# A change to a kernel

A Trainium2 kernel in raw Bass. Each change is traced through the code before it is run; then its result is given, and at the end why.

## The inputs

From the reference program:

~~~python
D_MODEL = 1024
BATCH = 1
SEQ = 256
DEPTH = 2
GRID_W = 64
CTX_LEN = 256
HEAD_DIM = 64
Q_BLOCK = 128
ROPE_THETA = 10000.0
EPS = 1e-6
M_INIT = -1e30
M_HEADS = 4
M_HEAD_DIM = 128
M_WIDTH = M_HEADS * M_HEAD_DIM
M_CHUNK = 128
CONV_K = 3
G_HEADS = 8
G_KV_HEADS = 2
W_HEADS = 8
W_KV_HEADS = 2
WINDOW = 128
N_HEADS = 8
NB_ROWS = 8
NB_COLS = 16
N_BRANCH = 4
BRANCH_WIDTH = 512
N_EXPERTS = 32
N_GROUPS = 4
EXPERTS_PER_GROUP = N_EXPERTS // N_GROUPS
TOP_K = 2
D_EXPERT = 512
MOE_BLOCK = 128
PROJ_WIDTHS = (M_WIDTH, M_WIDTH, M_WIDTH, M_WIDTH, 4 * M_HEADS,
               G_HEADS * HEAD_DIM, G_KV_HEADS * HEAD_DIM, G_KV_HEADS * HEAD_DIM,
               W_HEADS * HEAD_DIM, W_KV_HEADS * HEAD_DIM, W_KV_HEADS * HEAD_DIM,
               N_HEADS * HEAD_DIM, N_HEADS * HEAD_DIM, N_HEADS * HEAD_DIM,
               N_BRANCH * D_MODEL)
N_PROJ = sum(PROJ_WIDTHS)
kernel_name = 'hybrid_mlstm_gqa_swa_natten_moe_dit_block'
_drawn_inputs = setup_inputs
def setup_inputs(seed: int = 0) -> dict:
    key = jax.random.key(seed)
    ks = jax.random.split(key, 32)
    f32 = jnp.float32
    L, D = DEPTH, D_MODEL
    def nrm(k, shape, scale):
        return jax.random.normal(k, shape, f32) * scale
    gate_base = jnp.array([-1.0, 3.0], f32).reshape(1, 1, 2, 1)
    return {
        'x': nrm(ks[0], (BATCH, SEQ, D), 1.0),
        'c': nrm(ks[1], (BATCH, D), 1.0),
        'ctx': nrm(ks[2], (BATCH, CTX_LEN, D), 1.0),
        'c_ctx': nrm(ks[3], (D,), 1.0),
        'w_mod': nrm(ks[4], (L, D, 6 * D), 0.5 * D ** -0.5),
        'b_mod': nrm(ks[5], (L, 6 * D), 0.02),
        'norm1_g': 1.0 + nrm(ks[6], (L, D), 0.05),
        'norm2_g': 1.0 + nrm(ks[7], (L, D), 0.05),
        'w_in': nrm(ks[8], (L, D, N_PROJ), D ** -0.5),
        'm_conv_w': nrm(ks[9], (L, CONV_K, 2 * M_WIDTH), CONV_K ** -0.5),
        'm_conv_b': nrm(ks[10], (L, 2 * M_WIDTH), 0.02),
        'm_gate_b': gate_base + nrm(ks[11], (L, 2, 2, M_HEADS), 0.2),
        'm_norm_g': 1.0 + nrm(ks[12], (L, M_WIDTH), 0.05),
        'g_qnorm': 1.0 + nrm(ks[13], (L, HEAD_DIM), 0.05),
        'g_knorm': 1.0 + nrm(ks[14], (L, HEAD_DIM), 0.05),
        'w_sink': nrm(ks[15], (L, W_HEADS), 0.5),
        'n_rel_bias': nrm(ks[16], (L, N_HEADS, 2 * NB_ROWS - 1, 2 * NB_COLS - 1), 0.5),
        'w_branch': nrm(ks[17], (L, N_BRANCH, BRANCH_WIDTH, D), BRANCH_WIDTH ** -0.5),
        'w_out': nrm(ks[18], (L, D, D), D ** -0.5),
        'w_router': nrm(ks[19], (D, N_EXPERTS), D ** -0.5),
        'router_bias': nrm(ks[20], (N_EXPERTS,), 0.01),
        'e_gate': nrm(ks[21], (L, N_EXPERTS, D, D_EXPERT), D ** -0.5),
        'e_up': nrm(ks[22], (L, N_EXPERTS, D, D_EXPERT), D ** -0.5),
        'e_down': nrm(ks[23], (L, N_EXPERTS, D_EXPERT, D), D_EXPERT ** -0.5),
        'final_g': 1.0 + nrm(ks[24], (D,), 0.05),
    }
def setup_inputs(seed=0):
    import zlib
    import numpy as np
    out = dict(_drawn_inputs(seed))
    spreads = {}
    factors = {'m_conv_b': 12.215,
     'g_qnorm': 3.029,
     'g_knorm': 2.696,
     'w_sink': 30.399,
     'n_rel_bias': 3.141}
    for name, (base, spread) in spreads.items():
        noise = np.random.default_rng([zlib.crc32(name.encode()), seed]).standard_normal(out[name].shape)
        drawn = base * np.exp(spread * noise) if base else spread * noise
        out[name] = __import__('jax').numpy.asarray(drawn.astype(out[name].dtype))
    for name, factor in factors.items():
        out[name] = (out[name] * factor).astype(out[name].dtype)
    return out
~~~

## The kernel

This version passes the check below. Parts that the changes do not touch are left out, as marked.

~~~python
from contextlib import ExitStack
import numpy as np
import concourse.bass as bass
from concourse import mybir
F32 = mybir.dt.float32
I32 = mybir.dt.int32
U32 = mybir.dt.uint32
ALU = mybir.AluOpType
ACT = mybir.ActivationFunctionType
AX = mybir.AxisListType
P = 128
D = 1024
# ... lines 13 to 20 left out
KT_D = D // P
# ... lines 22 to 196 left out
def hybrid_moe_kernel(nc, ins, out):
# ... lines 198 to 200 left out
    with ctx:
# ... lines 202 to 210 left out
        craw = sb("craw", [P, 2, KT_D])
        csil = sb("csil", [P, 2, KT_D])
# ... lines 213 to 300 left out
        ss = small[:, 0:4]
# ... lines 302 to 317 left out
        ready_table = sb("ready_table", [P, 1])
# ... lines 319 to 332 left out
        c_loaded = sem("c_loaded")
        x_tile = [sem(f"x_tile{t}") for t in range(4)]
        x_var = sem("x_var")
        x_std = sem("x_std")
# ... lines 337 to 349 left out
        csil_ready = sem("csil_ready")
# ... lines 351 to 360 left out
        var_ready = sem("var_ready")
# ... lines 362 to 571 left out
        def _(sp):
            sp.dma_start(craw[:, 0, :], ins["c"]).then_inc(c_loaded, 16)
            sp.dma_start(craw[:, 1, :], ins["c_ctx"]).then_inc(c_loaded, 16)
            for l in range(L):
                for at, (dst, src, wait, arrived) in enumerate(blocks[l]):
# ... lines 577 to 582 left out
                    if (l, at) == (0, 3):
                        for t in range(4):
                            for h, name in enumerate(("x", "ctx")):
                                sp.dma_start(X[h * HALF:h * HALF + HALF, t, :],
                                             ins[name][0, t * HALF:t * HALF + HALF, :]).then_inc(x_tile[t], 16)
# ... lines 588 to 773 left out
                        put(2 * i + j, j)
                fetch(EXPERTS - 1, 1)
                for e in range(EXPERTS - 4, EXPERTS):
                    put(e, e % 2)
                step.n = base + EXPERTS - 4
                pool.wait_ge(cnt_ready, l + 1)
                most = pool.value_load(cnt_i[0:1, l, EXPERTS:EXPERTS + 1], min_val=0, max_val=TOK)
                for j in range(2):
                    pool.wait_ge(ys_stored[j], stored_before(l + 1))
                def fetch_outputs(rows_):
                    if l < L - 1:
                        for t in range(4):
                            for k in range(2):
                                at = dest_i[:, l, 4 * k + t:4 * k + t + 1].bitcast(U32)
                                dst = (XE, YS)[k][:, t, :] if t < 2 else YG[:, 2 * (t - 2) + k, :]
                                pool.indirect_dma_start(dst, None, rows_, bass.IndirectOffsetOnAxis(at, 0)).then_inc(yg_full[t], 16)
                        return
                    pool.wait_ge(both_halves, 1)
                    for u in range(2):
                        for k in range(2):
                            at = dest2[:, 2 * k + u:2 * k + u + 1].bitcast(U32)
                            pool.indirect_dma_start((XE, YS)[k][:, u, :], None, rows_,
                                                    bass.IndirectOffsetOnAxis(at, 0)).then_inc(yg_full[u], 16)
                pool.wait_ge(dest_ready, l + 1)
                with pool.If(most > cap):
                    pool.wait_ge(slots_cleared, 16 * sum(N_BLK))
                    for k in range(2):
                        for t in range(4):
                            pool.indirect_dma_start(
                                slot_dram[l], bass.IndirectOffsetOnAxis(dest_i[0:PN, l, 4 * k + t:4 * k + t + 1].bitcast(U32), 0),
                                tokid[0:PN, 4 * l + t:4 * l + t + 1], None).then_inc(slots_written[l], 16)
                    pool.wait_ge(slots_written[l], 128)
                    pool.memset(XE[:, 0, :], 0.0).then_inc(ov_zero[l], 1)
                    pool.wait_ge(ov_zero[l], 1)
                    n_rows = (N_BLK[l] - 1) * cap * EXPERTS // P
                    pool.dma_start(ys_dram[l][cap * EXPERTS:, :].rearrange("(a p) d -> p a d", p=P),
                                   XE[:, 0:1, :].to_broadcast([P, n_rows, D])).then_inc(ov_cleared[l], 16)
                    pool.wait_ge(ov_cleared[l], 16)
                    with pool.Fori(1, N_BLK[l]) as b:
                        with pool.Fori(0, EXPERTS) as e:
                            have = pool.value_load(cnt_i[0:1, l, bass.ds(e, 1)], min_val=0, max_val=TOK)
                            with pool.If(have > b * cap):
                                n = pool.snap(n_ov, min_val=0, max_val=4096)
                                row = b * (cap * EXPERTS) + e
                                slots = slot_dram[l].rearrange("(r e) o -> r (e o)", e=EXPERTS)
                                pool.dma_start(idx[0:cap, 0:1], slots[bass.ds(b * cap, cap), bass.ds(e, 1)],
                                               allow_slow_non_contiguous=True).then_inc(ovi, 16)
                                wait_alone(pool, (ovi, 16 * n + 16))
                                pool.indirect_dma_start(XE[0:cap, 0, :], None, h2_dram[l],
                                                        bass.IndirectOffsetOnAxis(idx[0:cap, 0:1].bitcast(U32), 0),
                                                        bounds_check=4 * PN - 1, oob_is_err=False).then_inc(ovx, 16)
                                for c, w in enumerate(("e_gate", "e_up", "e_down")):
                                    if c == 2:
                                        wait_alone(pool, (ov_g, n + 1))
                                    dst = (OVA, OVB, OVA)[c].rearrange("p (k n) -> p k n", k=8 if c < 2 else 4)
                                    order = "a (p k) n -> p (a k) n" if c < 2 or TILED[l] else "a (k p) n -> p (a k) n"
                                    src = ins[w][l, bass.ds(e, 1)].rearrange(order, p=P)
                                    pool.dma_start(dst, src).then_inc(ov_w[c], 16)
                                wait_alone(pool, (ov_yd, n + 1))
                                ysv = ys_dram[l].rearrange("(r e) d -> r e d", e=EXPERTS)
                                for hf in range(2):
                                    part = YS[0:cap, 0:1, hf * 512:hf * 512 + 512]
                                    pool.dma_start(ysv[bass.ds(b * cap, cap), bass.ds(e, 1), hf * 512:hf * 512 + 512],
                                                   part).then_inc(ov_st, 16)
                                pool.wait_ge(ov_st, 32 * n + 32)
                                pool.reg_add(n_ov, n_ov, 1)
                    fetch_outputs(ys_dram[l])
                with pool.Else():
                    fetch_outputs(ys_dram[l][0:cap * EXPERTS, :])
        @block.scalar
        def _(act):
            step = Steps(act, act_step)
            n_ov = act.alloc_register("act_overflows")
            act.reg_mov(n_ov, 0)
            def evac(g, dst, src, func=ACT.Copy, scale=1.0):
                bank = dense_wait(act, g)
                act.activation(dst, src(bank), func, scale=scale).then_inc(dense_free[g % N_DENSE], 1)
            def scale_first(l, t):
                y0, _, w0, _ = fetched(l, t)
                act.wait_ge(yg_full[t], 32 * (l + 1))
# ... lines 854 to 859 stand in the diff
                NQ = qt * P
                def part_evac(n):
                    evac(G[l, "mod_p", n], PART[n % 2], lambda b: b[:, :])
                def mod_evac(n):
                    at = 512 * MOD_ORDER[n]
                    evac(G[l, "mod_a", n], MODA[:, at:at + 512], lambda b: b[:, :])
                def square(t):
# ... lines 867 to 872 stand in the diff
                part_evac(2)
                if l:
                    scale_first(l - 1, 0)
                mod_evac(1)
# ... lines 877 to 885 stand in the diff
                    scale_first(l - 1, 3)
                    square(1)
                    square(2)
                    square(3)
# ... lines 890 to 901 stand in the diff
                        dst = HT[:, 4 * hf:4 * hf + 4, :].rearrange("p k (s t c) -> p k s t c", s=2, t=4)[:, :, :, t, :]
                        evac(G[l, "ht", 2 * t + hf], dst,
                             lambda b: b[:, :].rearrange("p (k s c) -> p k s c", k=4, s=2))
                for n, (T_, cols) in enumerate([(QT[:, j, 0:NQ], j) for j in range(4)] + [(KT[:, j, :], j) for j in range(4)]):
                    act.wait_ge(conv_ready, 8 * l + n + 1)
                    act.activation(T_, T_, ACT.Silu).then_inc(act_evac, 1)
                evac(G[l, "mif_parts", 0], IF_PARTS, lambda b: b[:, :])
                for t in range(4):
                    evac(G[l, "mv", t], V[:, t, :], lambda b: b[:, :])
                if l == 0:
                    act.wait_ge(par_loaded, N_PAR)
                act.wait_ge(fabs_ready, l + 1)
                step(act.activation(fe, fabs, ACT.Exp, scale=-1.0))
                act.activation(fe, fe, ACT.Ln, bias=1.0).then_inc(fln_ready, 1)
                def pt_evac(a, w):
                    act.wait_ge(pt_full, a + 1)
                    dst = A_PT[:, a % 2, :]
                    if a >= 2:
                        act.wait_ge(o_full, a - 1)
                    act.activation(dst[:, 0:w], ps[6 + a % 2][:, 0:w], ACT.Copy).then_inc(pt_ready[a % 2], 1)
                for t in range(qt):
                    evac(G[l, "mo", t], SGO[:, t, :], lambda b: b[:, :], ACT.Tanh, scale=0.5)
                def spread_evac(h):
                    if h >= 2:
                        act.wait_ge(cb_used, MH * l + h - 1)
                    for d in range(2):
                        g = G[l, "cb", 2 * h + d]
                        evac(g, CBS[:, h % 2, d, :], lambda b: b[:, :])
                        act.wait_ge(dense_free[g % N_DENSE], (g // N_DENSE + 1))
                    act.sem_inc(cb_ready, 1)
                def out_transposed(b):
                    for t in range(qt):
                        evac(G[l, "ot" + b, t], OT[b][:, :, t * P:t * P + P],
                             lambda b_: b_[:, :].rearrange("p (k c) -> p k c", k=4))
                def operands_transposed(b):
                    for t in range(qt):
                        evac(G[l, "qt" + b, t], SET[b]["QT"][:, :, t * P:t * P + P],
                             lambda b_: b_[:, :].rearrange("p (k c) -> p k c", k=4))
                    evac(G[l, "kt" + b, 0], SET[b]["KT1"], lambda b_: b_[:, :])
                def fill(b, i):
                    for k in due(l, b, i):
                        name, j = fill_groups(l, b)[k]
                        g = G[l, name, j]
                        if name[:4] == "gate":
                            if b != "A":
                                act.wait_ge(mg_done, 32 * l + 8 * (STAGES.index(b) - 1) + j + 1)
                            evac(g, SG[:, j, 0:NQ], lambda b_: b_[:, 0:NQ], ACT.Tanh, scale=0.5)
                        elif name == "nq":
                            evac(g, SET["D"]["QT"][:, j, 0:NQ], lambda b_: b_[:, 0:NQ])
                        elif name == "nk":
                            evac(g, SET["D"]["KT"][:, j, :], lambda b_: b_[:, :])
                        elif name == "nv":
                            evac(g, SET["D"]["V"][:, j, :], lambda b_: b_[:, :])
                        elif name in ("gq", "wq"):
                            evac(g, SET["BC"[name == "wq"]]["QN"][j].rearrange("p (j s c) -> p j s c", j=4, s=2),
                                 lambda b_: b_[:, :].rearrange("p (s j c) -> p j s c", s=2, j=4))
                        elif name in ("gkv", "wkv"):
                            evac(g, SET["BC"[name == "wkv"]]["KV"][:, j, :], lambda b_: b_[:, 0:256])
                a0, todo = ITEMS[l, "A"]
                spread_evac(0)
                for i in range(stage_steps(l, "A")):
                    if i < len(todo):
                        h, q = todo[i]
                        lat = q < 2
                        own = 0 if lat else 256
                        act.wait_ge(mx_ready, a0 + i + 1)
                        for d in range(2):
                            act.activation(DW[:, i % 2, d, own:own + 256], DW[:, i % 2, d, own:own + 256], ACT.Exp,
                                           bias=mx[:, i % 2, d, 3:4])
                            if lat:
                                act.activation(DW[:, i % 2, d, 256:512], CBS[:, h % 2, d, 256:512], ACT.Exp,
                                               bias=mx[:, i % 2, d, 3:4])
                            last = act.activation(guard[:, i % 2, d:d + 1], bb[:, q, 4 * d + h:4 * d + h + 1], ACT.Exp,
                                                  bias=mx[:, i % 2, d, 3:4], scale=-1.0)
                        last.then_inc(w_ready, 1)
                    if 1 <= i <= len(todo):
                        pt_evac(a0 + i - 1, 512 if todo[i - 1][1] < 2 else 256)
                    if i < len(todo) and spread_head(l, i) is not None:
                        spread_evac(spread_head(l, i))
                    if i == stage_steps(l, "A") - 1:
                        act.wait_ge(hss_ready, l + 1)
                        act.activation(hss[:, 0:4 * qt], hss[:, 0:4 * qt], ACT.Sqrt).then_inc(hstd_ready, 1)
                    fill("A", i)
                def attention(b, sqrt_at=None):
# ... lines 986 to 994 left out
                    def exponentials(i):
# ... lines 996 to 1001 left out
                        for hf in range(2):
                            last = act.activation(PB[:, hf, 0:512 - lo], SP_[:, hf, lo:512], ACT.Exp, bias=nms[:, at + hf:at + hf + 1],
                                                  scale=0.125, accum_out=rsum[:, at + hf:at + hf + 1])
                        last.then_inc(pair_exp, 1)
                    for i in range(n + 1):
# ... lines 1007 to 1010 left out
                        if i == sqrt_at:
                            act.wait_ge(bss_ready, l + 1)
                            act.activation(bss, bss, ACT.Sqrt).then_inc(bstd_ready, 1)
# ... lines 1014 to 1021 left out
                def deviation(t):
                    n = 4 * l + t + 1
                    act.wait_ge(x_mid, n)
                    act.activation(H2[0:PN, t, :], X[0:PN, t, :], ACT.Square,
                                   accum_out=ss[0:PN, t:t + 1]).then_inc(h2_sum_ready, 1)
                    act.wait_ge(h2_var_ready, n)
                    act.activation(ss[0:PN, t:t + 1], ss[0:PN, t:t + 1], ACT.Sqrt).then_inc(h2_std_ready, 1)
# ... lines 1029 to 1043 left out
                act.activation(ready_table[:, :], ones[:, 0:1], ACT.Sigmoid)
# ... lines 1045 to 1075 left out
            for u in range(2):
                act.wait_ge(x_done, 4 * (L - 1) + u + 1)
                act.activation(HTOK[:, u, :], X[:, u, :], ACT.Square, accum_out=ss[:, u:u + 1]).then_inc(ss_ready, 1)
                act.wait_ge(var_ready, L + u + 1)
                act.activation(ss[:, u:u + 1], ss[:, u:u + 1], ACT.Sqrt).then_inc(std_ready, 1)
        @block.tensor
        def _(pe):
            emitted = [0]
            def dense(g, mms):
                assert g == emitted[0], (g, emitted)
                emitted[0] += 1
                if g >= N_DENSE:
                    pe.wait_ge(dense_free[g % N_DENSE], g // N_DENSE)
                bank = ps[g % N_DENSE]
                ins_ = mms(bank)
                ins_.then_inc(dense_full, 1)
            def project_features(l, name, w, tiles, cols):
                for j in tiles:
                    def mms(bank):
                        for k in range(KT_D):
                            m = pe.matmul(bank[:, 0:cols], w[:, k, j * P:j * P + P], HT[:, k, 0:cols],
                                          start=k == 0, stop=k == KT_D - 1)
                        return m
                    dense(G[l, name, j], mms)
            def project_tokens(l, name, w, tiles, width):
                for t in tiles:
                    def mms(bank):
                        for k in range(KT_D):
                            m = pe.matmul(bank[:, 0:width], HT[:, k, t * P:t * P + P], w[:, k, 0:width],
                                          start=k == 0, stop=k == KT_D - 1)
                        return m
                    dense(G[l, name, t], mms)
            def keep_clock(n):
                for _ in range(n):
                    pe.matmul(ps[7][:, :], ident, consts[:, 0:512], start=True, stop=True)
            n_ov = pe.alloc_register("pe_overflows")
            pe.reg_mov(n_ov, 0)
            for l in range(L):
                PN = rows(l)
                qt = q_tiles(l)
                NQ = qt * P
                def modulation_sum(b, j):
                    pe.wait_ge(acc_ready, sum_index(l, b, j) + 1)
                    both = l < L - 1
                    def mms(bank):
                        for s in range(2):
                            at = s * HALF if both else 0
                            m = pe.matmul(bank[at:at + HALF, :], ones[:, 0:HALF], ACC[:, s, :],
                                          start=both or s == 0, stop=both or s == 1)
                        return m
                    dense(G[l, "sum" + b, j], mms)
                def modulation_parts(j):
                    pe.wait_ge(cs_ready, l + 1)
                    w = weights(pe, (l, "mod", j))
                    def mms(bank):
                        for k in range(KT_D):
                            t = 32 * (k % 4)
                            m = pe.matmul(bank[t:t + 32, :], CS[:, k, :], w[:, k, :], start=k < 4, stop=k >= 4)
                        return m
                    dense(G[l, "mod_p", j], mms)
                def modulation_row(j):
                    parts = G[l, "mod_p", j]
                    pe.wait_ge(pick_loaded, 16 * (l + 1))
                    pe.wait_ge(dense_free[parts % N_DENSE], parts // N_DENSE + 1)
                    def mms(bank):
                        pe.matmul(bank[:, :], PICK, PART[j % 2], start=True, stop=False)
                        if l:
                            pe.wait_ge(next_loaded, 32 * l)
                        else:
                            pe.wait_ge(mod_loaded, 32)
                        at = 512 * MOD_ORDER[j]
                        return pe.matmul(bank[:, :], one_row[:, :], MODA[0:1, at:at + 512], start=False, stop=True)
                    dense(G[l, "mod_a", j], mms)
                def transposes(g, srcs, pn=P):
                    def mms(bank):
                        for k, s in enumerate(srcs):
                            m = pe.transpose(bank[:, k * pn:k * pn + pn], s, ident[0:pn, 0:pn])
                        return m
                    dense(g, mms)
                modulation_parts(0)
                for n in range(4):
                    if n < 3:
                        modulation_parts(n + 1)
# ... lines 1159 to 1165 stand in the diff
                        transposes(G[l, "ht", 2 * t + hf], [HTOK[:, t, (4 * hf + k) * P:(4 * hf + k + 1) * P] for k in range(4)])
                    if l == 0 and t < 3:
                        keep_clock(1)
                def evacuated(last):
                    for g in range(last - N_DENSE + 1, last + 1):
                        pe.wait_ge(dense_free[g % N_DENSE], g // N_DENSE + 1)
                evacuated(G[l, "ht", 7])
                project_features(l, "mq", weights(pe, (l, "mq")), range(4), NQ)
                project_features(l, "mk", weights(pe, (l, "mk")), range(4), TOK)
                if l == 0:
                    pe.wait_ge(par_loaded, N_PAR)
                def gate_parts(bank):
                    for k in range(KT_D):
                        at = 32 * (k % 4)
                        m = pe.matmul(bank[at:at + 32, :], w_if[:, k, :, :].rearrange("p l c -> p (l c)"), HT[:, k, :], start=k < 4, stop=k >= 4)
                    return m
                dense(G[l, "mif_parts", 0], gate_parts)
                project_tokens(l, "mv", weights(pe, (l, "mv")), range(4), 512)
                parts = G[l, "mif_parts", 0]
                pe.wait_ge(dense_free[parts % N_DENSE], parts // N_DENSE + 1)
                def gate_rows(bank):
                    for t in range(4):
                        m = pe.matmul(bank[:, t * 16:t * 16 + 16], IF_PARTS[:, t * P:t * P + P], const("fold")[:, 16 * l:16 * l + 16],
                                      start=True, stop=True)
                    return m
                dense(G[l, "mif", 0], gate_rows)
                project_tokens(l, "mo", weights(pe, (l, "mo")), range(qt), 512)
                pe.wait_ge(lf_ready, l + 1)
                def running_sums(bank):
                    rows_ = bank[:, 0:32].rearrange("p (t c) -> p t c", t=4)
                    pe.matmul(rows_[:, :, 0:4], const("from_here"), lf[:, :, 0:4], start=True, stop=False)
                    pe.matmul(rows_[:, :, 4:8], const("up_to_here"), lf[:, :, 4:8], start=False, stop=False)
                    for s in (2, 3):
                        pe.matmul(rows_[:, 0:2, :], ones, lf[:, s:s + 1, :].to_broadcast([P, 2, 8]), start=False, stop=False)
                    for t, s, d in ((3, 2, 0), (1, 0, 0), (2, 3, 1), (0, 1, 1)):
                        m = pe.matmul(rows_[:, t, 4 * d:4 * d + 4], ones, lf[:, s, 4 * d:4 * d + 4], start=False, stop=t == 0)
                    return m
                dense(G[l, "cum", 0], running_sums)
                def spread(h):
                    for d in range(2):
                        def mms(bank):
                            for s in range(4):
                                m = pe.matmul(bank[:, s * P:s * P + P],
                                              cc[:, s, 4 * d + h:4 * d + h + 1].to_broadcast([P, P]), ident,
                                              start=True, stop=True)
                            return m
                        dense(G[l, "cb", 2 * h + d], mms)
                def out_transposed(b):
                    pe.wait_ge(o_ready, 4 * l + STAGES.index(b) + 1)
                    for t in range(qt):
                        transposes(G[l, "ot" + b, t], [O[:, t, k * P:k * P + P] for k in range(4)])
                def operands_transposed(b):
                    pe.wait_ge(rot_ready, 2 * l + "BC".index(b) + 1)
                    for t in range(qt):
                        transposes(G[l, "qt" + b, t], [SET[b]["QN"][t][:, k * P:k * P + P] for k in range(4)])
                    transposes(G[l, "kt" + b, 0], [SET[b]["KV"][:, t, 0:P] for t in range(4)])
                def gate(b, ft):
                    w = weights(pe, (l, "gate" + b, ft // 4))
                    def mms(bank):
                        for k in range(KT_D):
                            m = pe.matmul(bank[:, 0:NQ], w[:, k, (ft % 4) * P:(ft % 4) * P + P], HT[:, k, 0:NQ],
                                          start=k == 0, stop=k == KT_D - 1)
                        return m
                    dense(G[l, "gate" + b, ft], mms)
                def value(b, ft):
                    if ft == 0 and b == "A":
                        evacuated(G[l, "otA", qt - 1])
                    elif ft == 0:
                        pe.wait_ge(o_ready, 4 * l + STAGES.index(b) + 1)
                    wb = weights(pe, (l, "val" + b))
                    def mms(bank):
                        for k in range(4):
                            m = pe.matmul(bank[:, 0:NQ], wb[:, k, ft * P:ft * P + P], OT[b][:, k, 0:NQ],
                                          start=k == 0, stop=k == 3)
                        return m
                    dense(G[l, "val" + b, ft], mms)
                def fill(b, groups):
                    for k in groups:
                        name, j = fill_groups(l, b)[k]
                        if name[:4] == "gate":
# ... lines 1246 to 1411 left out
                keep_clock(4)
# ... lines 1413 to 1417 left out
                keep_clock(8)
# ... lines 1419 to 1441 left out
                keep_clock(4)
# ... lines 1443 to 1563 left out
                most = pe.value_load(cnt_i[0:1, l, EXPERTS:EXPERTS + 1], min_val=0, max_val=TOK)
                with pe.If(most > cap):
                    pe.wait_ge(y_done, eb + EXPERTS + 1)
                    with pe.Fori(1, N_BLK[l]) as b:
                        with pe.Fori(0, EXPERTS) as e:
                            have = pe.value_load(cnt_i[0:1, l, bass.ds(e, 1)], min_val=0, max_val=TOK)
                            with pe.If(have > b * cap):
                                n = pe.snap(n_ov, min_val=0, max_val=4096)
                                wait_alone(pe, (ovx, 16 * n + 16))
                                turn_tokens(0, cap).then_inc(ov_xt, 1)
                                pe.wait_ge(ov_xtr, n + 1)
                                pe.wait_ge(ov_w[0], 16 * n + 16)
                                hidden(2, OVA.rearrange("p (k n) -> p k n", k=8)).then_inc(ov_g, 1)
                                pe.wait_ge(ov_w[1], 16 * n + 16)
                                hidden(3, OVB.rearrange("p (k n) -> p k n", k=8)).then_inc(ov_u, 1)
                                pe.wait_ge(ov_w[2], 16 * n + 16)
                                pe.wait_ge(ov_hid, n + 1)
                                w = OVA.rearrange("p (k n) -> p k n", k=4)
                                if TILED[l]:
                                    turn_hidden(0).then_inc(ov_ht, 1)
                                    wait_alone(pe, (ov_htr, n + 1))
                                    down_tiled(w).then_inc(ov_y, 2)
                                else:
                                    pe.sem_inc(ov_ht, 1)
                                    down(0, w, 0).then_inc(ov_y, 1)
                                    down(1, w, 0).then_inc(ov_y, 1)
                                pe.wait_ge(ov_yd, n + 1)
                                pe.reg_add(n_ov, n_ov, 1)
        @block.vector
        def _(dve):
            step = Steps(dve, dve_step)
            n_ov = dve.alloc_register("dve_overflows")
            dve.reg_mov(n_ov, 0)
            def free(g, ins_):
                ins_.then_inc(dense_free[g % N_DENSE], 1)
            def free_step(g, ins_):
                ins_.then_inc(dense_free[g % N_DENSE], 1)
                dve.wait_ge(dense_free[g % N_DENSE], g // N_DENSE + 1)
            sum_ops = [0]
            dve.wait_ge(csil_ready, 1)
            def spread_c():
                for s in range(2):
                    dst = CS[:, :, s * 16:s * 16 + 16]
                    last = dve.tensor_copy(dst, csil[:, s, :].unsqueeze(2).to_broadcast([P, KT_D, 16]))
                step(last)
                dve.memset(one_row[:, :], 1.0).then_inc(cs_ready, 1)
            def add_output(l, t):
                y0, y1, *w = fetched(l, t)
                dve.wait_ge(yg_full[t], 32 * (l + 1))
                dve.wait_ge(y_scaled, 4 * l + t + 1)
                step(dve.scalar_tensor_tensor(out=y0, in0=y1, scalar=w[1], in1=y0, op0=ALU.mult, op1=ALU.add))
                dve.tensor_tensor(y0, y0, GA2[:, :], ALU.mult).then_inc(yg_used, 1)
                dve.wait_ge(yg_used, 4 * l + t + 1)
                dve.tensor_tensor(X[:, t, :], X[:, t, :], y0, ALU.add).then_inc(x_done, 1)
                dve.wait_ge(x_done, 4 * l + t + 1)
            for l in range(L):
                PN = rows(l)
                qt = q_tiles(l)
                NQ = qt * P
                def modulated(dst, pn, t, scale, shift, done):
                    step(dve.scalar_tensor_tensor(out=dst[0:pn, t, :], in0=X[0:pn, t, :], scalar=rstd[0:pn, t:t + 1],
                                                  in1=scale[0:pn, :], op0=ALU.mult, op1=ALU.mult))
                    dve.tensor_tensor(dst[0:pn, t, :], dst[0:pn, t, :], shift[0:pn, :], ALU.add).then_inc(done, 1)
                def mod_arrived(n):
                    g = G[l, "mod_a", n]
                    dve.wait_ge(dense_free[g % N_DENSE], g // N_DENSE + 1)
                if l == 0:
                    spread_c()
                    dve.wait_ge(mod_loaded, 32)
                else:
                    for t in range(4):
                        add_output(l - 1, t)
                    dve.wait_ge(next_loaded, 32 * l)
                mod_arrived(0)
                mod_arrived(1)
                step(dve.scalar_tensor_tensor(out=MODA[:, D:2 * D], in0=MODA[:, D:2 * D], scalar=1.0, in1=G1,
                                              op0=ALU.add, op1=ALU.mult))
                def add_shift(t):
                    dve.tensor_tensor(HTOK[:, t, :], HTOK[:, t, :], MODA[:, 0:D], ALU.add).then_inc(h_ready, 1)
                def add_scale(t):
# ... lines 1644 to 1658 stand in the diff
                    dve.tensor_scalar(ss[:, :], ss[:, :], 1.0 / D, EPS, ALU.mult, ALU.add).then_inc(var_ready, 1)
                    dve.wait_ge(std_ready, l + 1)
                    step(dve.reciprocal(rstd[:, :], ss[:, :]))
                    for t in range(4):
                        last = add_scale(t)
                    step(last)
                    mod_arrived(2)
                    mod_arrived(3)
                    for t in range(4):
                        add_shift(t)
                if l == 0:
                    dve.wait_ge(consts_loaded, 16)
                    dve.wait_ge(par_loaded, N_PAR)
                    step(dve.tensor_scalar(nsink[:, :, :], sink[:, :, :], -1.0, None, ALU.mult))
                for n in range(8):
                    T_ = (QT if n < 4 else KT)[:, n % 4, :]
                    segs = 2 if (n >= 4 or NQ == TOK) else 1
                    g = G[l, "mq" if n < 4 else "mk", n % 4]
                    bank = dense_wait(dve, g)
                    w3 = segs * 256
                    def seg(ap, a, b_):
                        return ap[:, 0:w3].rearrange("p (s c) -> p s c", s=segs)[:, :, a:b_]
                    if n == 0:
                        dve.wait_ge(h_ready, 4 * l + 4)
                    step(dve.tensor_scalar(T_[:, 0:w3], bank[:, 0:w3], conv_w[:, l, 1, n:n + 1], conv_b[:, l, n:n + 1],
                                           ALU.mult, ALU.add))
                    step(dve.scalar_tensor_tensor(out=seg(T_, 1, 256), in0=seg(bank, 0, 255), scalar=conv_w[:, l, 0, n:n + 1],
                                                  in1=seg(T_, 1, 256), op0=ALU.mult, op1=ALU.add))
                    free_step(g, dve.scalar_tensor_tensor(out=seg(T_, 0, 255), in0=seg(bank, 1, 256),
                                                          scalar=conv_w[:, l, 2, n:n + 1], in1=seg(T_, 0, 255),
                                                          op0=ALU.mult, op1=ALU.add))
                    dve.sem_inc(conv_ready, 1)
                g = G[l, "mif", 0]
                bank = dense_wait(dve, g)
                free_step(g, dve.tensor_tensor(ifb[:, :, :], bank[:, 0:64].rearrange("p (t c) -> p t c", t=4),
                                               gate_b[:, l, :].unsqueeze(1).to_broadcast([P, 4, 16]), ALU.add))
                gv = ifb[:, :, :].rearrange("p t (d g h) -> p t d g h", d=2, g=2)
                step(dve.tensor_copy(fx.rearrange("p t (d h) -> p t d h", d=2), gv[:, :, :, 1, :]))
                dve.scalar_tensor_tensor(out=fabs, in0=fx, scalar=-1.0, in1=fx, op0=ALU.mult, op1=ALU.max).then_inc(fabs_ready, 1)
                dve.wait_ge(fln_ready, l + 1)
                dve.scalar_tensor_tensor(out=lf, in0=fx, scalar=0.0, in1=fe, op0=ALU.min, op1=ALU.subtract).then_inc(lf_ready, 1)
                g = G[l, "cum", 0]
                bank = dense_wait(dve, g)
                sums = bank[:, 0:32].rearrange("p (t c) -> p t c", t=4)
                step(dve.tensor_copy(bb[:, :, :], sums))
                free_step(g, dve.tensor_tensor(cc[:, :, :].rearrange("p t (d h) -> p t d h", d=2), gv[:, :, :, 0, :],
                                               sums.rearrange("p t (d h) -> p t d h", d=2), ALU.subtract))
                dve.sem_inc(cc_ready, 1)
                def o_evac(a, dst):
                    dve.wait_ge(o_full, a + 1)
                    dve.tensor_copy(dst, ps[3][:, 0:MD]).then_inc(o_done, 1)
                a0, todo = ITEMS[l, "A"]
                w_base = sum(len(ITEMS[m, "A"][1]) for m in range(l))
                def decay(i):
                    h, q = todo[i]
                    own = 0 if q < 2 else 256
                    if q == 0:
                        dve.wait_ge(cb_ready, MH * l + h + 1)
                    for d in range(2):
                        strip = const(("fwd", "bwd")[d])
                        at = P - (q % 2) * P
                        w_, m_ = DW[:, i % 2, d, :], mx[:, i % 2, d, :]
                        step(dve.tensor_tensor(w_[:, own:own + 256], CBS[:, h % 2, d, own:own + 256],
                                               strip[:, at:at + 256], ALU.add))
                        dve.tensor_reduce(m_[:, 0:1], w_[:, own:own + 256], AX.X, ALU.max)
                        src = CBS[:, h % 2, d, 256:512] if q < 2 else w_[:, 256:512]
                        step(dve.tensor_reduce(m_[:, 1:2], src, AX.X, ALU.max))
                        dve.tensor_reduce(m_[:, 3:4], m_[:, 0:2], AX.X, ALU.max, negate=True).then_inc(
                            mx_ready if d else dve_half, 1)
                    if q == qt - 1:
                        dve.sem_inc(cb_used, 1)
                def weigh(i):
                    h, q = todo[i]
                    a = a0 + i
                    lo = 0 if q < 2 else 256
                    dve.wait_ge(s_full, a + 1)
                    dve.wait_ge(w_ready, w_base + i + 1)
                    w_ = DW[:, i % 2, :, :]
                    for d in range(2):
                        step(dve.scalar_tensor_tensor(out=w_[:, d, lo:512], in0=ps[4 + a % 2][:, lo:512], scalar=MD ** -0.5,
# ... lines 1739 to 1799 left out
                def accumulate(b, j, ops):
                    at = sum_index(l, b, j)
                    both = l < L - 1
                    for k, part in ops:
# ... lines 1804 to 1809 left out
                        c = csil[:, part if both else 0, (k if both else 2 * k + part):(k if both else 2 * k + part) + 1]
# ... lines 1811 to 2010 left out
                def second_norm(t):
                    n = 4 * l + t + 1
                    dve.wait_ge(h2_sum_ready, n)
                    dve.tensor_scalar(ss[0:PN, t:t + 1], ss[0:PN, t:t + 1], 1.0 / D, EPS, ALU.mult, ALU.add).then_inc(h2_var_ready, 1)
                    dve.wait_ge(h2_std_ready, n)
                    step(dve.reciprocal(rstd[0:PN, t:t + 1], ss[0:PN, t:t + 1]))
# ... lines 2017 to 2203 left out
            def final(u):
                dve.wait_ge(ss_ready, 4 * L + u + 1)
                dve.tensor_scalar(ss[:, u:u + 1], ss[:, u:u + 1], 1.0 / D, EPS, ALU.mult, ALU.add).then_inc(var_ready, 1)
                dve.wait_ge(std_ready, L + u + 1)
                step(dve.reciprocal(rstd[:, u:u + 1], ss[:, u:u + 1]))
# ... lines 2209 to 2243 left out
~~~

## The check

Each version is built for the chip and then run in the instruction-level simulator with its race detector on. The run must end, and the outputs must be finite and agree with the reference within bounds. A version can fail by a data race, a semaphore race, a deadlock, NaN or inf, wrong values, a read of memory that it has not written, or a refusal by the build. The simulator fills memory that was never written with NaN and refuses most reads of bytes that still belong to an earlier tile.

## Change 1, to the kernel above

~~~diff
--- before.py
+++ after.py
@@ -854,6 +854,7 @@
                 act.activation(y0, y0, ACT.Copy, scale=w0).then_inc(y_scaled, 1)
             act.wait_ge(c_loaded, 32)
             act.activation(csil[:, :, :], craw[:, :, :], ACT.Silu).then_inc(csil_ready, 1)
+            act.activation(ready_table[:, :], csil[:, 0, 0:1], ACT.Sqrt)
             for l in range(L):
                 PN = rows(l)
                 qt = q_tiles(l)
@@ -867,6 +868,12 @@
                     if l:
                         act.wait_ge(x_done, 4 * (l - 1) + t + 1)
                     act.activation(HTOK[:, t, :], X[:, t, :], ACT.Square, accum_out=ss[:, t:t + 1]).then_inc(ss_ready, 1)
+                def first_square(t):
+                    act.wait_ge(x_tile[t], 32)
+                    square(t)
+                def first_root(t):
+                    act.wait_ge(x_var, t + 1)
+                    act.activation(ss[:, t:t + 1], ss[:, t:t + 1], ACT.Sqrt).then_inc(x_std, 1)
                 part_evac(0)
                 part_evac(1)
                 mod_evac(0)
@@ -877,9 +884,14 @@
                 part_evac(3)
                 if l:
                     scale_first(l - 1, 1)
+                else:
+                    first_square(0)
                 mod_evac(2)
                 if l:
                     scale_first(l - 1, 2)
+                else:
+                    first_root(0)
+                    first_square(1)
                 mod_evac(3)
                 if l:
                     square(0)
@@ -890,12 +902,10 @@
                     act.wait_ge(var_ready, l + 1)
                     act.activation(ss[:, :], ss[:, :], ACT.Sqrt).then_inc(std_ready, 1)
                 else:
-                    for t in range(4):
-                        act.wait_ge(x_tile[t], 32)
-                        square(t)
-                        act.wait_ge(x_var, t + 1)
-                        act.activation(ss[:, t:t + 1], ss[:, t:t + 1], ACT.Sqrt).then_inc(x_std, 1)
-                    act.wait_ge(var_ready, 1)
+                    first_root(1)
+                    for t in (2, 3):
+                        first_square(t)
+                        first_root(t)
                     act.sem_inc(std_ready, 1)
                 for t in range(4):
                     for hf in range(2):
@@ -1159,7 +1169,7 @@
                     modulation_row(n)
                 if l == 0:
                     pe.wait_ge(consts_loaded, 16)
-                keep_clock(16 if l else 6)
+                keep_clock(16 if l else 1)
                 for t in range(4):
                     pe.wait_ge(h_ready, 4 * l + t + 1)
                     for hf in range(2):
@@ -1644,15 +1654,26 @@
                     return dve.scalar_tensor_tensor(out=HTOK[:, t, :], in0=X[:, t, :], scalar=rstd[:, t:t + 1],
                                                     in1=MODA[:, D:2 * D], op0=ALU.mult, op1=ALU.mult)
                 if l == 0:
-                    mod_arrived(2)
-                    mod_arrived(3)
-                    for t in range(4):
+                    def variance(t):
                         dve.wait_ge(ss_ready, t + 1)
                         dve.tensor_scalar(ss[:, t:t + 1], ss[:, t:t + 1], 1.0 / D, EPS, ALU.mult, ALU.add).then_inc(x_var, 1)
+                    def scaled(t):
                         dve.wait_ge(x_std, t + 1)
                         step(dve.reciprocal(rstd[:, t:t + 1], ss[:, t:t + 1]))
                         step(add_scale(t))
-                        add_shift(t)
+                    for t in range(2):
+                        variance(t)
+                        scaled(t)
+                    mod_arrived(2)
+                    mod_arrived(3)
+                    add_shift(0)
+                    variance(2)
+                    add_shift(1)
+                    scaled(2)
+                    variance(3)
+                    add_shift(2)
+                    scaled(3)
+                    add_shift(3)
                     dve.sem_inc(var_ready, 1)
                 else:
                     dve.wait_ge(ss_ready, 4 * (l + 1))
~~~

### Trace

1. The hunks in order.
 - ACT prologue: a new `act.activation(ready_table[:, :], csil[:, 0, 0:1], ACT.Sqrt)` directly after the Silu that writes `csil`.
 - ACT helpers: `first_square(t)` (waits `x_tile[t]`, increments `ss_ready`) and `first_root(t)` (waits `x_var`, increments `x_std`).
 - ACT, l = 0: square 0, root 0 and square 1 move between `mod_evac(1)` and `mod_evac(3)`.
 - ACT, l = 0 tail: root 1, then square and root for 2 and 3; `act.wait_ge(var_ready, 1)` is gone, `sem_inc(std_ready, 1)` stays.
 - PE: `keep_clock(6)` becomes `keep_clock(1)` at l = 0, on `ps[7]`.
 - DVE, l = 0: the per-tile loop is split into `variance`, `scaled` and `add_shift`, and `mod_arrived(2)`/`(3)` come after `scaled(1)`. Buffers: `ss`, `rstd`, `HTOK`, `MODA`.

2. First, operands and shapes of the new Sqrt. `ready_table` is `[P, 1]` F32 in SBUF; `csil[:, 0, 0:1]` is 128 partitions by 1 element of `csil [P, 2, KT_D]`. Both are legal for ScalarE. The later write `act.activation(ready_table[:, :], ones[:, 0:1], ACT.Sigmoid)` has the same destination, so the name exists and the shape fits.

3. Who writes `csil[:, 0, 0:1]` before that read? The line just above does: `act.activation(csil[:, :, :], craw[:, :, :], ACT.Silu).then_inc(csil_ready, 1)`. Is there a wait between them? The printed neighbours are the Silu, the Sqrt, then `for l in range(L)`. `csil_ready` is waited on by DVE (`dve.wait_ge(csil_ready, 1)`), not by ACT, and neither `step(...)` nor `act.wait_ge` separates the pair.

4. Does the queue alone order the pair? The Trainium skill, on the Vector engine page, states that a same-engine read-after-write needs a semaphore, and reports a ScalarE accumulator output used as the next op's scale being read stale. Strict FIFO on the ACT queue is therefore an issue order and not a data-visibility fence. The kernel treats ACT this way too: `step(act.activation(fe, fabs, ACT.Exp, scale=-1.0))` wraps the producer because the next line is `act.activation(fe, fe, ACT.Ln, bias=1.0)`. Here the Silu writes 16 elements per partition and the Sqrt reads element 0 of them with nothing waiting on completion. That is an unordered write and read of the same bytes, on every schedule.

5. Values of that read. Silu is negative for negative input, down to about -0.28. `c` is drawn as a normal, so about half of the 128 values are negative and Sqrt of them is not a real number. The result meant for `ready_table` would then be NaN in those partitions. No printed instruction reads `ready_table`, so the outputs would not carry it. This is a second blemish on the same line, and it is reached only once the operand has been read.

6. ACT reorder at l = 0: can it deadlock? Emitted PE groups are p0, p1, a0, p2, a1, p3, a2, a3. ACT evacuates p0, p1, a0, p2, a1, p3, then square 0, a2, root 0, square 1, a3, root 1. Square 0 needs `x_tile[0]` at 32, two DMAs of 16 issued by SP at `(l, at) == (0, 3)`. The waits around that SP point are in left-out lines; no printed line makes them depend on square 0. Root 0 needs `x_var >= 1`. DVE reaches `variance(0)` after `mod_arrived(0)` and `mod_arrived(1)`, both evacuated earlier, and `ss_ready >= 1`. No cycle.

7. Next trips. `scaled(0)` waits `x_std >= 1`, from root 0, which follows a2. PE row 2 needs PART slot 0 from `part_evac(2)`, already done. `variance(1)` waits `ss_ready >= 2`. Root 1 needs `x_var >= 2` and follows a3; row 3 needs `part_evac(3)`, issued before square 0. `scaled(1)` waits `x_std >= 2`, then `mod_arrived(2)` and `(3)` are met. Trip 2: square 2 makes `ss_ready` 3, `variance(2)` makes `x_var` 3, root 2 makes `x_std` 3. Trip 3 ends at 4 on each. Counters rise in order from one engine each, so no wait is met by the wrong increment.

8. Does `add_shift` read `MODA[:, 0:D]` too early? It comes after `mod_arrived(2)` and `(3)` in all four cases. The scale columns `D:2D` are guarded by `mod_arrived(0)` and `(1)` plus the `step` on the G1 operation. The l > 0 branch uses the same split, agreeing with `MOD_ORDER`. Each `scaled(t)` steps its last write of `HTOK[:, t, :]`, so the shift reads finished bytes.

9. `ss` columns: square 1 writes column 1 while DVE may touch column 0. Bytes are disjoint, and within a column square, variance, root and reciprocal are chained by `ss_ready`, `x_var` and `x_std`. `HTOK[:, t, :]` is written by Square, then by DVE after `x_std >= t + 1`. Whether `HTOK` shares bytes with `PART` stands in left-out lines; nothing printed says so.

10. Removed `act.wait_ge(var_ready, 1)`: at l = 1 ACT waits `var_ready >= 2`, reachable only after both DVE increments. `std_ready` is incremented by ACT alone, and DVE waits for 2 at l = 1. That closes the question of a lost order. `keep_clock(1)` only shortens a run of writes to `ps[7]`, whose value is not used there.

11. Weighing. The schedule rework holds on the printed lines. The added Sqrt does not: it reads `csil` one instruction after the ACT write with no semaphore wait, which happens in the prologue on every schedule, ahead of everything else that changed. The NaN ranks behind it, since it follows the racing read. The forecast is a data race on `csil`.

Verdict before the run: it fails with a data race (chance of passing: 8 in 100).

### Result

The version failed with a data race.

~~~text
RaceCondition: Single-core race (core 0)
READ(csil) without proper synchronization with prior op WRITE(csil) which is Activation instruction #1, but this READ is only synchronized with Activation instructions through #0.
Prior Instruction I-1168 : ACT Activation wait:S[c_loaded]>=32 out=[dt.float32@csil_set:[[16, 128], [1, 16]]] in=[dt.float32@craw_set:[[16, 128], [1, 16]], 0, 1, 0] func=ActivationFunctionType.Silu  update:S[csil_ready]++1
Current Instruction I-1169 : ACT Activation out=[dt.float32@ready_table_set:[[1, 128], [1, 1]]] in=[dt.float32@csil_set:[[16, 128], [1, 1]], 0, 1, 0] func=ActivationFunctionType.Sqrt 
~~~

## Trying a fix

Steps 3, 4 and 11 found this fault. I-1168 is the Silu, Activation #1, updating `csil_ready`; I-1169 is the added Sqrt, synchronized only through #0. It needs `csil_ready` at 1. Step 5's negative operand is mended too: `scale=0.0` makes it zero.

~~~diff
--- before.py
+++ after.py
@@ -855,5 +855,6 @@
             act.wait_ge(c_loaded, 32)
             act.activation(csil[:, :, :], craw[:, :, :], ACT.Silu).then_inc(csil_ready, 1)
-            act.activation(ready_table[:, :], csil[:, 0, 0:1], ACT.Sqrt)
+            act.wait_ge(csil_ready, 1)
+            act.activation(ready_table[:, :], csil[:, 0, 0:1], ACT.Sqrt, scale=0.0)
             for l in range(L):
                 PN = rows(l)
~~~

The Silu raises `csil_ready` to 1 on completion, so the new wait orders its write before the Sqrt and depends on nothing later. No count changes, and zero times a finite value keeps the root finite. What remains is a fault the first one hid: `square(0)` and `square(1)` now write `HTOK` before the last modulation rows, and any bytes shared there rest on left-out lines. The printed counter chains hold, so passing is likely. Chance of passing: 86 in 100.

The patched version passed the check.

The pass confirms that the wait on `csil_ready` cures the race; the patched version was not run on a chip. ACT now holds the Sqrt and what follows until the Silu completes, and gives up that overlap. No run tested `scale=0.0` alone, so no run shows its need. Reading `craw` instead, already ordered by `act.wait_ge(c_loaded, 32)`, would need no new wait. The doubt about `HTOK` was a guess at left-out lines; the check reports nothing there.

## Why change 1 failed

The rule that decides the case is that issue order on one engine, TensorE apart, does not make an earlier compute write visible to the next instruction. The Trainium skill's Vector engine page gives it, with a measured ScalarE case. Before the change ACT read nothing of `csil` directly after the Silu in the printed lines, and DVE, which does use it, first waits on `csil_ready`.

By that page such a stale read is possible on a chip, though its measured ScalarE case is an accumulator output used as the next op's scale, not a tensor input as here. It reaches only `ready_table`, which no printed line reads, so the outputs would likely be unharmed (not run).

The trace in hindsight. Steps 3 and 4 decided it, and both hold. Step 5's second blemish, Sqrt of negative `csil` values, is absent from the patched version, where `scale=0.0` makes the argument zero; no run shows whether the check would have objected to it. Step 8's "agreeing with `MOD_ORDER`" rested on a left-out line, and step 10's "value is not used there" for `ps[7]` on a partial view. The patched version keeps every other hunk of change 1 and passed, which settles in the simulator the doubts of steps 6 to 10 about deadlock, the `HTOK` and `ss` order and the removed `var_ready` wait.

To carry over. When an activation is added only to bring in a table early, check who last wrote its input: an operand written by an earlier instruction, on ACT or on another engine, needs a wait in ACT's stream that covers that write (for ACT's own write an explicit drain serves too), unless an earlier one there already does. This holds even if the result is discarded.
